# A change to a kernel

A Trainium2 kernel in raw Bass. Each change is traced through the code before it is run; then its result is given, and at the end why.

## The inputs

From the reference program:

~~~python
D_MODEL = 1024
BATCH = 1
SEQ = 128
DEPTH = 2
DEC_BATCH = 1
DEC_SEQ = 256
PAST_LEN = 128
GRID_W = 64
EPS = 1e-6
N_MOD = 6
POOL_GROUPS = 4
POOL_WINDOWS = (2, 4, 8, 16)
POOL_DIM = D_MODEL // 2
POOL_GROUP_DIM = POOL_DIM // POOL_GROUPS
ATT_HEADS = 4
ATT_QK_DIM = 64
ATT_V_DIM = 2 * ATT_QK_DIM
ATT_QK_TOTAL = ATT_HEADS * 2 * ATT_QK_DIM
ATT_DIM = ATT_HEADS * ATT_V_DIM
ROPE_BASE = 10000.0
Q_BLOCK = 128
SSD_DIM = D_MODEL // 2
SSD_HEAD_DIM = 64
SSD_HEADS = SSD_DIM // SSD_HEAD_DIM
SSD_GROUPS = 2
SSD_STATE = 128
SSD_CONV_W = 3
SSD_CHUNK = 128
SSD_XBC_DIM = SSD_DIM + 2 * SSD_GROUPS * SSD_STATE
MIX_DIM = POOL_DIM + ATT_DIM + SSD_DIM
IN_SIZES = (POOL_DIM, ATT_QK_TOTAL, ATT_QK_TOTAL, ATT_DIM, SSD_DIM, SSD_XBC_DIM, 2 * SSD_HEADS)
IN_DIM = sum(IN_SIZES)
FFN_DIM = ((8 * D_MODEL // 3 + 127) // 128) * 128
FFN_CONV_W = 3
kernel_name = 'hybrid_flow_prefix_trunk'
~~~

The reference program's inputs, by name, type and shape:

~~~text
x_prompt: float32 [1, 128, 1024]
x_sample: float32 [1, 256, 1024]
c: float32 [1, 1024]
cache_attn_k: float32 [1, 2, 128, 4, 2, 64]
cache_attn_v: float32 [1, 2, 128, 4, 128]
state_ssd: float32 [1, 2, 2, 8, 64, 128]
c_ctx: float32 [1024]
w_mod: float32 [2, 1024, 6144]
b_mod: float32 [2, 6144]
norm1_g: float32 [2, 1024]
w_in: float32 [2, 1024, 3600]
pool_w: float32 [2, 4, 128, 128]
pool_scale: float32 [2, 512]
att_lambda: float32 [2, 4, 64]
att_subln_g: float32 [2, 128]
ssd_conv_w: float32 [2, 3, 1024]
ssd_conv_b: float32 [2, 1024]
ssd_dt_bias: float32 [2, 2, 8]
ssd_A_log: float32 [2, 2, 8]
ssd_D: float32 [2, 8]
ssd_norm_g: float32 [2, 512]
w_gate: float32 [2, 1024, 3072]
b_gate: float32 [2, 3072]
w_branch: float32 [2, 1536, 1024]
w_out: float32 [2, 1024, 1024]
norm2_g: float32 [2, 1024]
ffn_w_up: float32 [2, 1024, 5632]
ffn_conv_w: float32 [2, 3, 5632]
ffn_conv_b: float32 [2, 5632]
ffn_w_down: float32 [2, 2816, 1024]
final_norm_g: float32 [1024]
~~~

## The kernel

This version passes the check below. Parts that the changes do not touch are left out, as marked.

~~~python
from contextlib import ExitStack
import numpy as np
import concourse.bass as bass
from concourse import mybir
F32 = mybir.dt.float32
F32R = mybir.dt.float32r
ALU = mybir.AluOpType
ACT = mybir.ActivationFunctionType
AX = mybir.AxisListType
P = 128
D = 1024
KT = D // P
DEPTH = 2
SEQ, LAT, PAST = 128, 256, 128
GRID_W = 64
EPS = 1e-6
CTX0 = LAT
# ... lines 18 to 20 left out
CHUNK0 = (0, P, CTX0)
NCH = 3
HEADS = 4
QK = 64
SCALE = QK ** -0.5
SSD_H, SSD_P, SSD_G = 8, 64, 2
# ... lines 27 to 34 left out
XBC, UU, QQ, KK, VV, ZZ, GATE, BRANCH, OUT, UP, DOWN = (
# ... lines 36 to 45 left out
DOWN_CUTS = ((0, 8), (8, 15), (15, FT))
# ... lines 47 to 52 left out
U_OF = {u: i for i, u in enumerate(UNITS)}
# ... lines 54 to 58 left out
MODT = 6 * KT
MOD_HEAD = 2 * KT
MOD_G2 = 5 * KT
PE_SCALE = (2, 4, 6)
# ... lines 63 to 67 left out
MIX0 = U_OF[(ZZ, 0, 0)]
# ... lines 69 to 105 left out
def mod_places():
    order = [*range(3 * KT), *range(4 * KT, MOD_G2), *range(3 * KT, 4 * KT), *range(MOD_G2, MODT)]
    tiles = [(l, m) for l in range(DEPTH) for m in order][MOD_HEAD:]
# ... lines 109 to 114 left out
    return dict(zip(units, tiles, strict=True))
# ... lines 116 to 122 left out
def stream_order():
    order = []
    for n in range(DEPTH * NU + MOD_LEAD):
        if n < DEPTH * NU:
            order.append((n // NU, "w", n % NU))
        l, u = divmod(n - MOD_LEAD, NU)
# ... lines 129 to 134 left out
for _u, (_k, _j, _c) in enumerate(UNITS):
    COLS[_u] = P * (DOWN_CUTS[_c][1] - DOWN_CUTS[_c][0]) if _k == DOWN else P * KT
PAR = {}
_at = 0
for _name, _n in (("n2g", KT), ("pscale", 4), ("subg", 1), ("li", 1), ("oml", 1),
                  ("cw", 24), ("cb", 8), ("ssdg", 4), ("ssdD", 4), ("bgate", 24), ("fw", 6 * FT), ("fb", 2 * FT),
                  ("dtb", 16), ("alog", 16), ("lam", 4 * QK), ("wdt", KT * 16), ("plw", 4 * P)):
# ... lines 142 to 145 left out
TAB = {}
_at = 0
for _name, _n in (("ident", P), ("eps", 1), ("sel", 16), ("ones", P), ("le", P), ("ge", P),
                  ("negf", P), ("negb", P), ("cos", LAT), ("sin", LAT), ("edge", 64)):
    TAB[_name] = (_at, _n)
# ... lines 151 to 164 stand in the diff
POOLING = (UU0 + 4, UU0 + 6, UU0 + 9, UU0 + 12)
Y_SLOTS = 2
SLOT_RMS = SLOT_Y + Y_SLOTS * NY + 1
Y_PARTS = ((0, 2), (2, 5), (5, 7))
GAP_PRODUCTS = 3
SLOT_SPLIT = U_OF[(GATE, 23, 0)] - MIX0
SLOT_RUNS = 5
ROW_SLOTS = (SLOT_Y - 2,) + tuple(SLOT_Y + Y_SLOTS * y + 1 for y in range(NY - 1))
def scan_task(s, lag=0):
    y_, rest = divmod(s - lag - SLOT_Y, Y_SLOTS)
# ... lines 175 to 177 left out
def count(l, per, i):
    return l * per + i + 1
class Steps:
    def __init__(self, eng, sem):
        self.eng, self.sem, self.n = eng, sem, 0
    def then(self, ins):
        ins.then_inc(self.sem, 1)
        self.n += 1
        self.eng.wait_ge(self.sem, self.n)
def tables():
    t = np.zeros((P, NTAB), np.float32)
    def put(name, a):
        at, n = TAB[name]
        t[:, at:at + n] = a
# ... lines 192 to 221 left out
def build(nc, wstream, whead, par, bias, tab, xs, xp, cvec, cvec_rows, kc, vc, st0, fng, y, newk, newv, news):
    ctx = ExitStack()
    with ctx:
        def sb(name, shape, dt=F32, where=ctx):
            return where.enter_context(nc.sbuf_tensor(name, shape, dt))
        def sem(name):
            return ctx.enter_context(nc.semaphore(name))
# ... lines 229 to 235 left out
        with ExitStack() as a:
# ... lines 237 to 240 left out
            ot = sb("ot", [P, HEADS, T], where=a)
# ... lines 242 to 258 left out
        with ExitStack() as a:
            head = sb("head", [P, MOD_HEAD, P * KT], where=a)
        sb("main_region", [P, 24 * T + 8 * T + 4 * T + 4 * UW + HEADS * T])
        with ExitStack() as a:
            qt = sb("qt", [P, HEADS, T], where=a)
# ... lines 264 to 270 stand in the diff
            hst = sb("hst", [P, 4, 4 * P], where=a)
            xw = sb("xw", [P, 4 * P], where=a)
            with ExitStack() as b:
                rst = sb("rst", [P, 4, T], where=b)
            ee = sb("ee", [P, 2, 4 * P], where=a)
# ... lines 276 to 294 left out
            runs = sb("runs", [P, P], where=a)
        cv = sb("cv", [P, 2, T])
# ... lines 297 to 299 left out
        sqa = sb("sqa", [P, T])
# ... lines 301 to 309 left out
        cs = sb("cs", [P, 2 * KT])
        csh = sb("csh", [P, 2 * KT])
        cst = sb("cst", [P, 2 * KT])
        bgh = sb("bgh", [P, 24])
        nlam = sb("nlam", [P, 1])
# ... lines 315 to 325 stand in the diff
        adt = sb("adt", [P, 48])
        with ExitStack() as a:
            lamt = sb("lamt", [P, 2, QK], where=a)
        sm = sb("sm", [P, 144])
        nac = sb("nac", [P, 48])
# ... lines 331 to 338 left out
        misc = ctx.enter_context(nc.psum_tensor("misc", [P, 512], F32))
        mix5 = ctx.enter_context(nc.psum_tensor("mix5", [P, 512], F32))
        mix6 = ctx.enter_context(nc.psum_tensor("mix6", [P, 512], F32))
        mix7 = ctx.enter_context(nc.psum_tensor("mix7", [P, 512], F32))
        dtc = gates[:, 13, :]
# ... lines 344 to 349 stand in the diff
        def prm_(name, i=0, n=1):
            at = PAR[name][0] + i
            return prm[:, at:at + n]
        wdt = prm_("wdt", 0, KT * 16).rearrange("p (k c) -> p k c", k=KT)
        def tab_(name):
            at, n = TAB[name]
            return tb[:, at:at + n]
        ident, ones, le, ge = (tab_(n) for n in ("ident", "ones", "le", "ge"))
# ... lines 358 to 438 left out
        nm_done = sem("nm_done")
        exp_done = sem("exp_done")
        a_done = sem("a_done")
        tr_done = sem("tr_done")
        at_done = sem("at_done")
        av_done = sem("av_done")
        o_done = sem("o_done")
        rooted = sem("rooted")
# ... lines 447 to 514 left out
        def _(sp):
            sp.dma_start(cs[:, :], cvec).then_inc(cs_in, 16)
            sp.dma_start(bm[:, :], bias).then_inc(cs_in, 16)
# ... lines 518 to 522 left out
            sp.dma_start(x[:, :, 0:LAT], xs).then_inc(x_in, 16)
            sp.dma_start(x[:, :, CTX0:T], xp).then_inc(x_in, 16)
# ... lines 525 to 547 left out
        def _(pool):
            step = Steps(pool, pool_step)
            nc.gpsimd.memset(cpad[:, :, :], 0.0).then_inc(zeroed, 1)
            def sum_square(j, n):
# ... lines 552 to 554 left out
                if j == 0:
                    nc.gpsimd.tensor_copy(sqa[:, :], th[:, 0, :]).then_inc(sq_sum, 1)
                else:
                    pool.wait_ge(sq_sum, POOLED_SQ * n + j)
                    nc.gpsimd.tensor_tensor(sqa[:, :], sqa[:, :], th[:, j % 2, :], ALU.add).then_inc(sq_sum, 1)
            def load_params(l):
                pool.dma_start(prm[:, :], par[l]).then_inc(par_in[l], 16)
            def load_cache(l):
                pool.dma_start(kt_[:, :, 0:PAST], kc[l]).then_inc(cache_in, 16)
                pool.dma_start(vv[:, 0, :], vc[l]).then_inc(cache_in, 16)
# ... lines 565 to 577 left out
            def pooling(l, j):
# ... lines 579 to 593 left out
                for (a, b), u0 in zip(SEGS, (ULAT, UCTX)):
# ... lines 595 to 599 left out
                    ins = nc.gpsimd.tensor_tensor(out[:, a:b], out[:, a:b], ut[:, j, u0:u0 + n], ALU.subtract)
# ... lines 601 to 621 left out
            for l in range(DEPTH):
# ... lines 623 to 628 left out
                for u in range(NU):
# ... lines 630 to 639 left out
                    if u == MIX0 + 8:
                        pool.wait_ge(qk_done, count(l, 2 * HEADS, 2 * HEADS - 1))
                        pool.dma_start(newk[l], kt_[:, :, PAST + CTX0:PAST + T]).then_inc(k_out, 16)
                        pool.wait_ge(v_in, count(l, NCH, NCH - 1))
                        pool.dma_start(newv[l], vv[:, 3, :]).then_inc(v_out, 16)
                    if u == MIX0 + SLOT_RUNS:
# ... lines 646 to 652 stand in the diff
                        for d in range(2):
                            pool.dma_start(hst[:, d, :], st0[l, d]).then_inc(state_in, 16)
                    if u == ENDS_OUT:
                        for d in range(2):
                            pool.wait_ge(ends_kept, count(l, 2, d))
                            pool.dma_start(news[l, d], ends[:, d, :]).then_inc(st_out, 16)
                    if u == MIX0 + SLOT_RMS:
                        for g in range(2):
                            pool.wait_ge(zsq_done, 2 * l + g + 1)
                            nc.gpsimd.tensor_tensor(rst[:, 2 * g, :], rst[:, 2 * g, :], rst[:, 2 * g + 1, :], ALU.add) \
                                .then_inc(zsq_sum, 1)
                    if BRANCH0 + 5 <= u < BRANCH0 + 9:
                        for j in (2 * (u - BRANCH0 - 5), 2 * (u - BRANCH0 - 5) + 1):
                            pool.wait_ge(gb_done, count(l, 24, KT + j))
                            nc.gpsimd.tensor_tensor(gates[:, j, :], gates[:, j, :], gates[:, KT + j, :], ALU.add) \
                                .then_inc(mg_done, 1)
                    if u == LATE_ROWS - 2:
                        pool.wait_ge(qk_done, count(l, 2 * HEADS, 2 * HEADS - 1))
# ... lines 671 to 687 left out
        def _(pe):
            mm = nc.tensor.matmul
            def mean_squares(l, i):
# ... lines 691 to 701 left out
                mm(mix5[:, B0:B1], ones, th[:, (KT - 1) % 2, B0:B1], start=False, stop=True).then_inc(misc_done, 1)
# ... lines 703 to 734 left out
            def scale_products(j):
                p = j // 2
                n, at = PE_SCALE.index(j), P * head_slots(p).index(KT + j)
# ... lines 738 to 816 left out
            def unit(l, u):
# ... lines 818 to 850 left out
                elif kind == DOWN:
                    g = G_OF[(DOWN, j)]
                    k0, k1 = DOWN_CUTS[part]
# ... lines 854 to 926 left out
            def time_transposes(l):
                misc_turn(l, M_DTT)
                for c in range(NCH):
                    last = mm(mz[:, 16 * c:16 * c + 16], dtc[0:32, CHUNK0[c]:CHUNK0[c] + P], tab_("sel")[0:32, :],
                              start=True, stop=True)
                last.then_inc(misc_done, 1)
            def cumulative(l):
# ... lines 934 to 939 left out
                mm(mz[:, 2 * n:4 * n], ones, adt[:, :], start=True, stop=True)
                pe.wait_ge(ada_done, l + 1)
                for c in range(NCH):
                    for d in range(2):
# ... lines 944 to 984 stand in the diff
                pe.wait_ge(cv_out, count(l, 8 + FT, 7))
                if c:
                    pe.wait_ge(xt_in, count(l, NCH, c - 1))
                else:
                    pe.wait_ge(o_done, count(l, NATT, NATT - 1))
                for j in range(4):
                    nc.tensor.transpose(mix5[:, P * j:P * j + P], xbc[:, j, tok], ident)
                for g in range(2):
                    nc.tensor.transpose(mix6[:, P * g:P * g + P], xbc[:, 4 + g, tok], ident)
                for g in range(2):
                    last = mm(mix6[:, P * (2 + g):P * (3 + g)], xbc[:, 4 + g, tok], xbc[:, 6 + g, tok],
                              start=True, stop=True)
                last.then_inc(xt_done, 1)
            def chunk_state(l, k):
# ... lines 999 to 1002 left out
                else:
                    pe.wait_ge(at_done, count(l, NATT, NATT - 1))
                for g in range(2):
                    last = mm(mix7[:, 2 * P * g:2 * P * g + 2 * P], bg[:, c, P * g:P * g + P],
                              xw[:, 2 * P * g:2 * P * g + 2 * P], start=True, stop=True)
                last.then_inc(cst_done, 1)
            def end_states(l):
                pe.wait_ge(xwe_done, 2 * (l + 1))
                for d, bank in enumerate((mix6, mix7)):
# ... lines 1012 to 1015 left out
            def scan_out(l, y_):
                c, g = divmod(y_, 2)
# ... lines 1018 to 1023 left out
                def term(i, n):
                    h = 4 * g + i
                    hs = slice(SSD_P * h, SSD_P * h + SSD_P)
                    ms = slice(P * i, P * i + P)
# ... lines 1028 to 1032 left out
                for i0 in (0, 2):
                    for n in range(nt):
                        for i in (i0, i0 + 1):
                            out = mix7[64 * (i % 2):64 * (i % 2) + 64, P * (i // 2):P * (i // 2) + P]
                            s_, m_ = term(i, n)
                            last = mm(out, s_, m_, start=(n == 0), stop=(n == nt - 1))
                last.then_inc(y_done, 1)
            def mixers(l, s):
                if 2 <= s < NATT + 2:
                    values(l, s - 2)
                if s < NATT:
                    scores(l, s)
                if 1 <= s < NATT + 1:
                    transposes(l, s - 1)
                if s == 0:
                    time_steps(l)
                if s == 1:
# ... lines 1050 to 1057 left out
                if SLOT_X <= s < SLOT_X + NCH:
                    if s == SLOT_X:
                        pe.wait_ge(exp_done, count(l, NATT, NATT - 1))
                    chunk(l, s - SLOT_X)
                if SLOT_A <= s < SLOT_A + 2:
                    pe.wait_ge(rooted, l + 1)
                    if s == SLOT_A:
                        pe.wait_ge(xt_in, count(l, NCH, NCH - 1))
                    else:
                        pe.wait_ge(on_done, count(l, HEADS, 1))
                    for i, bank in enumerate((mix5, mix6)):
                        for t in range(NCH):
                            last = nc.tensor.transpose(bank[:, CHUNK0[t]:CHUNK0[t] + P],
# ... lines 1071 to 1107 left out
        def _(act):
            af = nc.scalar.activation
            step = Steps(act, act_step)
            eps = tab_("eps")
            def hi(l, u):
                act.wait_ge(raw_in[raw_slot(u)], raw_value(l, u))
                if l * NU + u in BEHIND:
                    s = (l * NU + u) % NHL
                    act.wait_ge(joint_left, BEHIND.index(l * NU + u) + 1)
                    af(wh[:, s, 0:LEFT], raw[:, raw_slot(u), 0:LEFT], ACT.Copy).then_inc(hi_left, 1)
                    act.wait_ge(unit_used, l * NU + u - NHL + 1)
                    af(wh[:, s, LEFT:D], raw[:, raw_slot(u), LEFT:D], ACT.Copy).then_inc(hi_done, 1)
# ... lines 1120 to 1123 left out
                af(wh[:, s, 0:n], raw[:, raw_slot(u), 0:n], ACT.Copy).then_inc(hi_done, 1)
            def inv_rms(l, i, n):
                if i == 0 and l == 0:
                    act.wait_ge(misc_done, count(l, NMISC, i))
                    step.then(af(rs[:, :], mz, ACT.Ln, bias=eps, scale=1.0 / n))
                    af(rs[:, :], rs[:, :], ACT.Exp, scale=-0.5).then_inc(rs_ready, 1)
# ... lines 1130 to 1136 left out
                af(rs[:, A0:A1], rs[:, A0:A1], ACT.Exp, scale=-0.5).then_inc(rs_half, 1)
                act.wait_ge(misc_done, count(l, NMISC, i))
                step.then(af(rs[:, B0:B1], mix5[:, B0:B1], ACT.Ln, bias=eps, scale=1.0 / n))
                af(rs[:, B0:B1], rs[:, B0:B1], ACT.Exp, scale=-0.5).then_inc(rs_ready, 1)
            def high(l, full, dst, src):
                if full is not None:
                    act.wait_ge(h_full, count(l, NFULL, full))
                af(dst, src, ACT.Copy).then_inc(h_hi, 1)
# ... lines 1145 to 1148 left out
            def affine(b, scale, shift0, j):
                for v, (a0, a1) in enumerate(SEGS):
                    last = af(b[:, a0:a1], b[:, a0:a1], ACT.Identity, bias=mod[:, shift0 + j, v:v + 1],
                              scale=scale[:, j, v:v + 1])
                step.then(last)
            def transposed(j):
# ... lines 1155 to 1157 left out
                for half in range(2):
                    act.wait_ge(wt_done, 2 * n + half + 1)
                    af(wt[:, n % NWT, 4 * half:4 * half + 4, :].rearrange("p k c -> p (k c)"), wt_bank[half],
                       ACT.Copy).then_inc(wt_in, 1)
            def head_part(p):
# ... lines 1163 to 1166 left out
                af(part[:, 0:n], mix6[:, 0:n], ACT.Copy).then_inc(part_in, 1)
# ... lines 1168 to 1191 left out
            def prescale(l, nth):
                scale = sc2 if nth else sc1
# ... lines 1194 to 1202 left out
            def norm(l, nth):
                scale, shift0 = (sc2, 3 * KT) if nth else (sc1, 0)
# ... lines 1205 to 1220 left out
            def params(l):
# ... lines 1222 to 1225 left out
                af(wd[:, :, 0:16], wdt, ACT.Copy).then_inc(wd_hi, 1)
                act.wait_ge(lam_sum, l + 1)
                af(lams[:, 2:4], lams[:, 0:2], ACT.Exp).then_inc(lam_exp, 1)
            def row_tanh(n, rows, junk):
                act.wait_ge(crow_in, 16 * n)
                for v in range(2):
                    af(junk[:, v, :], rows[:, v, :], ACT.Tanh, scale=0.5).then_inc(crow_tanh, 1)
            def square(n, j):
# ... lines 1234 to 1236 left out
                af(th[:, j % 2, :], x[:, j, :], ACT.Square).then_inc(sq_done, 1)
            def evac(l, g):
# ... lines 1239 to 1254 left out
                elif kind == UU:
                    act.wait_ge(pads, l + 1)
                    af(ut[:, j, ULAT:ULAT + LAT], bank[:, 0:LAT], ACT.Copy)
                    af(ut[:, j, UCTX:UCTX + SEQ], bank[:, CTX0:T], ACT.Copy).then_inc(u_in, 1)
                elif kind in (QQ, KK):
                    dst = qt[:, j, :] if kind == QQ else kt_[:, j, PAST:PAST + T]
                    af(dst, bank[:, 0:T], ACT.Copy).then_inc(qk_in, 1)
                elif kind == VV:
                    af(vv[:, 1 + j, :], bank[:, :], ACT.Copy).then_inc(v_in, 1)
                elif kind == ZZ:
# ... lines 1265 to 1268 left out
                    af(th[:, j % 2, :], bank[:, 0:T], ACT.Tanh, scale=0.5).then_inc(z_tanh, 1)
                elif kind == GATE:
# ... lines 1271 to 1274 left out
                    af(gates[:, j, :], bank[:, 0:T], ACT.Tanh, bias=bgh[:, j:j + 1], scale=0.5).then_inc(g_done, 1)
            def conv_silu(l, g):
                kind, j = GROUPS[g]
                n = j if kind == XBC else 8 + j
                if kind == XBC or kind == UP and j % 2 == 0:
                    act.wait_ge(cv_done, count(l, NCONV, n))
                    b_ = j % 2
                    if kind == UP and j:
# ... lines 1283 to 1313 stand in the diff
                if s == 2:
                    act.wait_ge(dt_raw, l + 1)
                    step.then(af(dte[:, :], dte[:, :], ACT.Exp))
                    af(dte[:, :], dte[:, :], ACT.Ln, bias=1.0).then_inc(dt_log, 1)
                if s == 3:
                    act.wait_ge(sm_done, l + 1)
                    af(ede[:, :], sm[:, 48:144], ACT.Exp).then_inc(ede_done, 1)
                if s == SLOT_X:
                    act.wait_ge(k_out, 16 * (l + 1))
                    act.wait_ge(v_out, 16 * (l + 1))
                if SLOT_X <= s < SLOT_X + NCH:
                    c = s - SLOT_X
                    act.wait_ge(xt_done, count(l, NCH, c))
                    af(xt[:, c, :], mix5[:, :], ACT.Copy)
                    af(bg[:, c, :], mix6[:, :], ACT.Copy).then_inc(xt_in, 1)
                if s == SLOT_LN:
                    act.preload_act_table_set(LN_EXP)
                    act.wait_ge(dt_floor, l + 1)
                    af(dte[:, :], dte[:, :], ACT.Ln).then_inc(ln_done, 1)
                    act.wait_ge(o_done, count(l, NATT, NATT - 1))
                    step.then(af(oss[:, :], oss[:, :], ACT.Ln, bias=eps, scale=1.0 / P))
                    af(oss[:, :], oss[:, :], ACT.Exp, scale=-0.5).then_inc(ors_done, 1)
                if SLOT_A <= s < SLOT_A + 2:
                    for i, bank in enumerate((mix5, mix6)):
                        h = 2 * (s - SLOT_A) + i
                        act.wait_ge(ot_done, count(l, HEADS, h))
                        af(ot[:, h, :], bank[:, 0:T], ACT.Copy, scale=sg[:, 0:1]).then_inc(on_done, 1)
                if scan_task(s) is not None:
                    y_ = scan_task(s)
                    if y_ // 2 < 2:
                        if y_:
                            act.wait_ge(y_done, count(l, NY, y_ - 1))
                        else:
                            act.wait_ge(tr_done, count(l, NATT, NATT - 1))
                        for d, bank in enumerate(row_banks):
                            act.wait_ge(rows_in[d], 16 * count(l, NY, y_))
                            last = af(eb[:, d, :], bank[:, :], ACT.Exp)
                        last.then_inc(eb_done, 1)
                    act.wait_ge(d_done, count(l, NY, y_))
                    af(ee[:, :, :], ee[:, :, :], ACT.Exp).then_inc(e_done, 1)
                if s == SLOT_RMS - 1:
                    act.wait_ge(yz_done, count(l, NY, NY - 1))
                    act.wait_ge(y_done, count(l, NY, NY - 1))
                    for g in range(2):
                        af(rst[:, 2 * g:2 * g + 2, :], zz[:, 2 * g:2 * g + 2, :], ACT.Square).then_inc(zsq_done, 1)
                if s == SLOT_RMS + 1:
                    act.preload_act_table_set(LN_EXP)
                    for g, bank in enumerate(SUM_BANKS):
                        act.wait_ge(misc_done, count(l, NMISC, M_SSD + g))
                        af(rst[:, 2 * g, :], bank[:, 0:T], ACT.Ln, bias=eps, scale=0.5 / P).then_inc(z_ss, 1)
# ... lines 1364 to 1370 left out
            for j in range(KT):
                af(sq0[:, j, :], x[:, j, :], ACT.Square).then_inc(sq_done, 1)
            act.preload_act_table_set(LN_EXP)
            act.wait_ge(ones_in, 16)
            for l in range(DEPTH):
# ... lines 1376 to 1385 left out
                for u in range(NU):
# ... lines 1387 to 1393 left out
                    if ENDS_COPY <= u < ENDS_COPY + 2:
                        d = u - ENDS_COPY
                        act.wait_ge(ends_done, count(l, 2, d))
                        af(ends[:, d, :], (mix6, mix7)[d][:, :], ACT.Copy).then_inc(ends_kept, 1)
# ... lines 1398 to 1420 left out
                    if u == ENDS_KEEP:
                        act.wait_ge(h_lo, count(l, NSPLIT, SP_OP + 3))
                        af(bge[:, :], bg[:, 2, 0:2 * P], ACT.Copy)
                        af(xwe[:, 1, :], xt[:, 2, :], ACT.Copy).then_inc(xk_done, 1)
                    for g in done:
# ... lines 1426 to 1430 left out
                        if kind in (OUT, DOWN):
                            if j < KT - 1:
                                square(2 * l + (kind == DOWN), j)
                            if kind == DOWN and l + 1 == DEPTH and j < KT - 1:
# ... lines 1435 to 1437 left out
                                af(yt[:, j, :], x[:, j, :], ACT.Copy, scale=fg[:, j:j + 1]).then_inc(y_scaled, 1)
# ... lines 1439 to 1444 left out
                    if MIX0 <= u <= MIX0 + SLOT_RMS + 1:
                        s = u - MIX0
                        mixers(l, s)
                        if s == SLOT_SPLIT + 1:
                            act.wait_ge(on_done, HEADS * (l + 1))
# ... lines 1450 to 1461 left out
        def _(dve):
            ts, tt, stt = nc.vector.tensor_scalar, nc.vector.tensor_tensor, nc.vector.scalar_tensor_tensor
            step = Steps(dve, dve_step)
            def lo(l, u):
# ... lines 1466 to 1477 left out
                tt(wl[:, s, 0:n], raw[:, raw_slot(u), 0:n], wh[:, s, 0:n].bitcast(F32), ALU.subtract).then_inc(lo_done, 1)
            def low(l, i, dst, src, high_):
                dve.wait_ge(h_hi, count(l, NSPLIT, i))
                tt(dst, src, high_.bitcast(F32), ALU.subtract).then_inc(h_lo, 1)
# ... lines 1482 to 1485 left out
            def norm(l, nth):
                split0, shift0 = (SP_N2, 3 * KT) if nth else (SP_N1, 0)
                def full(j):
                    if j < 2:
                        dve.wait_ge(prescaled, 2 * norm_number(l, nth) + j + 1)
                        if j == 0:
                            dve.wait_ge(rs_half, norm_number(l, nth) + 1)
                            tt(ring[0][:, A0:A1], ring[0][:, A0:A1], rs[:, A0:A1], ALU.mult).then_inc(full_half, 1)
                            dve.wait_ge(rs_ready, 2 * l + nth + 1)
                            tt(ring[0][:, B0:B1], ring[0][:, B0:B1], rs[:, B0:B1], ALU.mult).then_inc(h_full, 1)
                            return
                        tt(ring[j], ring[j], rs[:, :], ALU.mult).then_inc(h_full, 1)
# ... lines 1498 to 1500 left out
                    tt(ring[j % 4], x[:, j, :], rs[:, :], ALU.mult).then_inc(h_full, 1)
# ... lines 1502 to 1517 left out
            def first_full(j):
                if j >= 4:
                    dve.wait_ge(h_lo, count(0, NSPLIT, SP_N1 + j - 4))
                tt(ring[j % 4], x[:, j, :], rs[:, :], ALU.mult).then_inc(h_full, 1)
# ... lines 1522 to 1548 left out
            def summed(lb, t0, t1):
                at = MODT * lb
# ... lines 1551 to 1557 left out
            def norm1_weight(l):
                at = DEPTH * MODT + l * KT
                return bm[:, at:at + KT]
            def row(v):
                dve.wait_ge(rows_made, v + 1)
                ts(crow[:, v, :], rows_ps[:, v, :], 2.0, None, ALU.mult).then_inc(crow_ready, 1)
# ... lines 1564 to 1571 left out
            def head_scale(p):
# ... lines 1573 to 1579 left out
                for t, tiles in ((0, [j0, j0 + 1]), (2, on_pe)):
                    if tiles:
                        a0, a1 = tiles[0], tiles[-1] + 1
# ... lines 1583 to 1588 left out
            def params(l):
# ... lines 1590 to 1592 left out
                nc.vector.reduce_sum(lams[:, 0:2], lamt[:, :, :], AX.X).then_inc(lam_sum, 1)
# ... lines 1594 to 1619 left out
            def conv_result(l, g):
# ... lines 1621 to 1629 left out
                else:
                    dve.wait_ge(cv_out, count(l, 8 + FT, 8 + j // 2))
                    dve.wait_ge(cv_done, count(l, NCONV, 8 + j))
                    tt(cv[:, 1, :], th[:, 0, :], cv[:, 1, :], ALU.mult).then_inc(h_full, 1)
            def rotate(l, kind, j):
                b = gates[:, 14 + (kind == KK), 0:LAT]
                dst = qt[:, j, 0:LAT] if kind == QQ else kt_[:, j, PAST:PAST + LAT]
                dve.wait_ge(qk_in, count(l, 2 * HEADS, j + HEADS * (kind == KK)))
# ... lines 1638 to 1641 left out
                tt(dst, dst, b, ALU.add).then_inc(qk_done, 1)
            def branch(l, g):
# ... lines 1644 to 1651 left out
                stt(out=gates[:, j, :], in0=gates[:, j, :], scalar=1.0, in1=acc[g % BANKS][:, 0:T],
                    op0=ALU.add, op1=ALU.mult).then_inc(gb_done, 1)
                if b == 2:
# ... lines 1655 to 1658 left out
                    tt(cv[:, j % 2, :], gates[:, jj, :], gates[:, j, :], ALU.add).then_inc(h_full, 1)
                    low_merged.append(jj)
            def update(l, g):
# ... lines 1662 to 1664 left out
                for v, (a0, a1) in enumerate(SEGS):
                    gate = g1h[:, j, v:v + 1] if kind == OUT else mod[:, 5 * KT + j, v:v + 1]
                    last = stt(out=x[:, j, a0:a1], in0=acc[g % BANKS][:, a0:a1], scalar=gate, in1=x[:, j, a0:a1],
                               op0=ALU.mult, op1=ALU.add)
# ... lines 1669 to 1672 left out
                        dve.wait_ge(x_new, KT * (n + 1))
                    else:
                        step.then(last)
                        dve.wait_ge(sq_sum, POOLED_SQ * (n + 1))
                    tt(th[:, j % 2, a0:a1], x[:, j, a0:a1], x[:, j, a0:a1], ALU.mult).then_inc(sq_last, 1)
# ... lines 1678 to 1698 stand in the diff
                if k:
                    dve.wait_ge(cst_done, count(l, 2, k - 1))
                else:
                    dve.wait_ge(wdc_done, l + 1)
                n = NCH * SSD_H
                w_ = wdc[:, n * d + SSD_H * c:n * d + SSD_H * c + SSD_H]
                tt(xw[:, :].rearrange("p (h q) -> p h q", h=SSD_H), xt[:, c, :].rearrange("p (h q) -> p h q", h=SSD_H),
                   w_.unsqueeze(2).to_broadcast([P, SSD_H, SSD_P]), ALU.mult).then_inc(xw_done, 1)
            def weighted_end(l, d):
                dve.wait_ge(xk_done, l + 1)
                at = (NCH * d + 2) * SSD_H
                if d:
                    dve.wait_ge(xwe_done, 2 * l + 1)
                tt(xwe[:, d, :].rearrange("p (h q) -> p h q", h=SSD_H), xwe[:, 1, :].rearrange("p (h q) -> p h q", h=SSD_H),
                   wdc[:, at:at + SSD_H].unsqueeze(2).to_broadcast([P, SSD_H, SSD_P]), ALU.mult).then_inc(xwe_done, 1)
            def enter_state(l, k):
# ... lines 1715 to 1718 left out
                step.then(tt(hst[:, 2 + k, :].rearrange("p (h q) -> p h q", h=SSD_H),
                             hst[:, d, :].rearrange("p (h q) -> p h q", h=SSD_H),
                             tot.unsqueeze(2).to_broadcast([P, SSD_H, SSD_P]), ALU.mult))
                tt(hst[:, 2 + k, :], hst[:, 2 + k, :], mix7[:, :], ALU.add).then_inc(st_done, 1)
            def decays(l, y_):
                c, g = divmod(y_, 2)
# ... lines 1725 to 1759 left out
            def mixers_a(l, s):
# ... lines 1761 to 1769 left out
                if s == 3:
# ... lines 1771 to 1776 left out
                    step.then(nc.vector.tensor_copy(runs[0:32 * NCH, :], mz[0:32 * NCH, 2 * P:3 * P]))
                    total = mz[:, 2 * n:4 * n].rearrange("p (c d h) -> p d c h", c=NCH, d=2)
                    for d in range(2):
                        last = tt(sm[:, 2 * n + n * d:3 * n + n * d].rearrange("p (c h) -> p c h", c=NCH), total[:, d],
                           sm[:, n * d:n * d + n].rearrange("p (c h) -> p c h", c=NCH), ALU.subtract)
                    last.then_inc(sm_done, 1)
                if SLOT_PW <= s < SLOT_PW + 4:
                    j = s - SLOT_PW
                    dve.wait_ge(misc_done, count(l, NMISC, M_PW + j))
                    ts(ut[:, j, 0:T], mz, prm_("pscale", j), None, ALU.mult).then_inc(op_done, 1)
# ... lines 1787 to 1791 left out
                if SLOT_S <= s < SLOT_S + 2:
                    enter_state(l, s - SLOT_S)
                if SLOT_S - 1 <= s < SLOT_S + 1:
                    weighted(l, s - SLOT_S + 1)
                if s == SLOT_LN + 1:
# ... lines 1797 to 1803 stand in the diff
                dve.wait_ge(ln_done, l + 1)
                for d in range(2):
                    last = tt(nac[:, 24 * d:24 * d + 24].rearrange("p (c h) -> p c h", c=NCH),
                              dte[:, :].rearrange("p (c h) -> p c h", c=NCH)[:, :, SSD_H * d:SSD_H * d + SSD_H],
                              sm[:, 24 * d:24 * d + 24].rearrange("p (c h) -> p c h", c=NCH), ALU.subtract)
                step.then(last)
            def chunk_weights(l):
                dve.wait_ge(ede_done, l + 1)
                for d in range(2):
                    last = tt(wdc[:, 24 * d:24 * d + 24].rearrange("p (c h) -> p c h", c=NCH),
# ... lines 1814 to 1816 left out
            def mixers_b(l, s):
                if s < NATT:
                    softmax_mix(l, s)
                if s in ROTATE_SLOTS:
                    i = ROTATE_SLOTS.index(s)
                    rotate(l, (QQ, KK)[i % 2], i // 2 + 1)
                if s == 2:
                    dve.wait_ge(dt_log, l + 1)
                    step.then(stt(out=dtt[:, :], in0=dtv[:, :], scalar=0.0, in1=dte[:, :], op0=ALU.max, op1=ALU.add))
                    ts(dte[:, :], dtt[:, :], TINY, None, ALU.max).then_inc(dt_floor, 1)
                    stt(out=adt[:, :].rearrange("p (c h) -> p c h", c=NCH), in0=dtt[:, :].rearrange("p (c h) -> p c h", c=NCH),
                        scalar=-1.0, in1=eal[:, :].unsqueeze(1).to_broadcast([P, NCH, 16]), op0=ALU.mult,
# ... lines 1829 to 1832 left out
                    for d in range(2):
                        at = slice(SSD_H * d, SSD_H * d + SSD_H)
# ... lines 1835 to 1854 left out
            ts(csh[:, :], cs[:, :], 0.5, None, ALU.mult).then_inc(cs_half, 1)
            dve.wait_ge(cs_tanh, 1)
            dve.wait_ge(zeroed, 1)
            stt(out=cpad[:, :, 0:2], in0=cst[:, :].rearrange("p (k v) -> p k v", v=2), scalar=1.0,
                in1=csh[:, :].rearrange("p (k v) -> p k v", v=2), op0=ALU.add, op1=ALU.mult).then_inc(cs_ready, 1)
            for l in range(DEPTH):
# ... lines 1861 to 1898 left out
                for u in range(NU):
# ... lines 1900 to 1927 left out
                    for g in done:
# ... lines 1929 to 1935 left out
                        if kind == ZZ:
                            dve.wait_ge(z_tanh, count(l, 4, j))
                            stt(out=zz[:, j, :], in0=th[:, j % 2, :], scalar=1.0, in1=acc[g % BANKS][:, 0:T],
                                op0=ALU.add, op1=ALU.mult).then_inc(z_done, 1)
# ... lines 1940 to 2010 left out
def kernel(**inputs):
# ... lines 2012 to 2019 left out
    for l in range(DEPTH):
# ... lines 2021 to 2034 left out
        for name, a in cols.items():
            at, n = PAR[name]
# ... lines 2037 to 2076 left out
    nk = res["out_newk_dram"].reshape(DEPTH, 2, QK, HEADS, SEQ).transpose(0, 4, 3, 1, 2)
    nv = res["out_newv_dram"].reshape(DEPTH, SEQ, HEADS, 2 * QK)
    ns = res["out_news_dram"].reshape(DEPTH, 2, P, SSD_H, SSD_P).transpose(0, 1, 3, 4, 2)
    return tuple(np.ascontiguousarray(a[None]) for a in (yt[CTX0:], yt[:LAT], nk, nv, ns))
~~~

## The check

Each version is built for the chip and then run in the instruction-level simulator with its race detector on. The run must end, and the outputs must be finite and agree with the reference within bounds. A version can fail by a data race, a semaphore race, a deadlock, NaN or inf, wrong values, a read of memory that it has not written, or a refusal by the build. The simulator fills memory that was never written with NaN and refuses most reads of bytes that still belong to an earlier tile.

## Change 1, to the kernel above

~~~diff
--- before.py
+++ after.py
@@ -151,14 +151,15 @@
     _at += _n
 NTAB = _at
 TAB_FIRST = TAB["le"][0]
-NATT = HEADS * NCH
+TASKS = tuple((h, chunks) for h in range(HEADS) for chunks in ((0,), (1, 2)))
+NATT = len(TASKS)
 NY = NCH * SSD_G
 NMISC = 11
 NCONV = 8 + 2 * FT
 M_DT, M_DTT, M_SM, M_PW, M_SSD, M_N2 = 1, 2, 3, 4, 8, 10
 S_TASKS = ((0, 0), (1, 1))
 ENDS_KEEP, ENDS_WEIGH, ENDS_COPY, ENDS_OUT = BRANCH0 + 7, (OUT0, OUT0 + 1), DOWN0 + 3, DOWN0 + 6
-ROTATE_SLOTS = (0, 1, 2, 3, 5, 6)
+ROTATE_SLOTS = (0, 1, 2, 3, 4, 5)
 SLOT_PW, SLOT_X, SLOT_A, SLOT_S, SLOT_Y = 4, 14, 17, 17, 19
 SLOT_LN = SLOT_X + 1
 SLOT_WDC = 7
@@ -264,7 +265,8 @@
             kt_ = sb("kt", [P, HEADS, PAST + T], where=a)
             vv = sb("vv", [P, 4, 4 * P], where=a)
             pr = sb("pr", [P, 2, 2, PAST + LAT], where=a)
-            at_ = sb("at", [P, 2, PAST + LAT], where=a)
+            at_ = sb("at", [P, 2 * (PAST + LAT) + P], where=a)
+            prc = sb("prc", [P, P], where=a)
         with ExitStack() as a:
             xt = sb("xt", [P, NCH, 4 * P], where=a)
             bg = sb("bg", [P, NCH, 4 * P], where=a)
@@ -315,11 +317,11 @@
         lams = sb("lams", [P, 4])
         sg = sb("sg", [P, 1])
         eal = sb("eal", [P, 16])
-        mxb = sb("mxb", [P, 2, 2])
-        nmb = sb("nmb", [P, 2, 2])
-        rsm = sb("rsm", [P, 2, 2])
-        oss = sb("oss", [P, NATT])
-        rcp = sb("rcp", [P, 3])
+        mxb = sb("mxb", [P, 2, 4])
+        nmb = sb("nmb", [P, 2, 4])
+        rsm = sb("rsm", [P, 2, 4])
+        oss = sb("oss", [P, HEADS * NCH])
+        rcp = sb("rcp", [P, 6])
         dtv = sb("dtv", [P, 48])
         dte = sb("dte", [P, 48])
         dtt = sb("dtt", [P, 48])
@@ -344,6 +346,20 @@
         head_bank = [(mix7, mix5)[p % 2][:, 8 * (p // 2):8 * (p // 2) + 8] for p in range(KT // 2)]
         wt_bank = (acc[3], misc[:, :])
         mz = misc[:, 0:T]
+        LAST = slice(3 * P, 4 * P)
+        def score_banks(t):
+            if t < 2:
+                return mix5[:, 0:PAST + LAT], mix6[:, 0:PAST + LAT]
+            return mix6[:, LAST], mix7[:, LAST]
+        def weight_tiles(i, t):
+            if t < 2:
+                return pr[:, i % 2, 0, :], pr[:, i % 2, 1, :]
+            return prc[:, :], at_[:, 2 * (PAST + LAT):]
+        def turned(i):
+            a0 = (PAST + LAT) * (i % 2)
+            return at_[:, a0:a0 + P * (3 if i % 2 == 0 else 4)]
+        def value_bank(t):
+            return mix5[:, LAST] if t < 2 else misc[:, LAST]
         SUM_BANKS = (misc, mix5)
         row_banks = (rowf, rowb)
         ring = [cv[:, 0, :], cv[:, 1, :], th[:, 0, :], th[:, 1, :]]
@@ -646,7 +662,7 @@
                         put_runs(l)
                     if u - MIX0 in ROW_SLOTS:
                         load_rows(l, ROW_SLOTS.index(u - MIX0))
-                    if u == MIX0 + NATT + 2:
+                    if u == MIX0 + SLOT_X:
                         pool.wait_ge(av_done, count(l, NATT, NATT - 1))
                         pool.wait_ge(k_out, 16 * (l + 1))
                         pool.wait_ge(v_out, 16 * (l + 1))
@@ -944,41 +960,43 @@
                         last = mm(mz[32 * c:32 * c + 32, 2 * P:3 * P], ada[:, c, d, :], tri[d], start=(d == 0), stop=(d == 1))
                 last.then_inc(misc_done, 1)
             def scores(l, i):
-                h, t = divmod(i, NCH)
-                nk, k0 = (PAST + LAT, 0) if t < 2 else (SEQ, PAST + CTX0)
-                if t == 0:
+                h, chunks = TASKS[i]
+                if i % 2 == 0:
                     pe.wait_ge(qk_done, count(l, 2 * HEADS, 2 * h + 1))
                 if i == 0:
                     pe.wait_ge(cache_in, 32 * (l + 1))
                 if i:
                     pe.wait_ge(exp_done, count(l, NATT, i - 1))
-                for m_, bank in enumerate((mix5, mix6)):
-                    q = slice(QK * m_, QK * m_ + QK)
-                    last = mm(bank[:, 0:nk], qt[q, h, CHUNK0[t]:CHUNK0[t] + P], kt_[q, h, k0:k0 + nk],
-                              start=True, stop=True)
+                for t in chunks:
+                    nk, k0 = (PAST + LAT, 0) if t < 2 else (SEQ, PAST + CTX0)
+                    for m_, out in enumerate(score_banks(t)):
+                        q = slice(QK * m_, QK * m_ + QK)
+                        last = mm(out, qt[q, h, CHUNK0[t]:CHUNK0[t] + P], kt_[q, h, k0:k0 + nk], start=True, stop=True)
                 last.then_inc(s_done, 1)
             def transposes(l, i):
-                n = 3 if i % NCH < 2 else 1
                 pe.wait_ge(a_done, count(l, NATT, i))
                 if i:
                     pe.wait_ge(at_done, count(l, NATT, i - 1))
                 elif l == 0:
                     pe.wait_ge(scale_ready, KT // 2)
-                for b in range(n):
+                for b in range(3):
                     last = nc.tensor.transpose(mix7[:, P * b:P * b + P], pr[:, i % 2, 0, P * b:P * b + P], ident)
+                if i % 2:
+                    last = nc.tensor.transpose(mix7[:, LAST], prc[:, :], ident)
                 last.then_inc(tr_done, 1)
             def values(l, i):
-                h, t = divmod(i, NCH)
+                h, chunks = TASKS[i]
                 if i == 0:
                     pe.wait_ge(v_in, count(l, NCH, NCH - 1))
                 pe.wait_ge(at_done, count(l, NATT, i))
                 pe.wait_ge(exp_done, count(l, NATT, min(i + 1, NATT - 1)))
                 if i:
                     pe.wait_ge(o_done, count(l, NATT, i - 1))
-                tiles = (0, 1, 2) if t < 2 else (3,)
-                for b, v in enumerate(tiles):
-                    last = mm(mix5[:, 3 * P:4 * P], at_[:, i % 2, P * b:P * b + P], vv[:, v, P * h:P * h + P],
-                              start=(b == 0), stop=(b == len(tiles) - 1))
+                for t in chunks:
+                    tiles = (0, 1, 2) if t < 2 else (3,)
+                    for b, v in enumerate(tiles):
+                        last = mm(value_bank(t), turned(i)[:, P * v:P * v + P], vv[:, v, P * h:P * h + P],
+                                  start=(b == 0), stop=(b == len(tiles) - 1))
                 last.then_inc(av_done, 1)
             def chunk(l, c):
                 tok = slice(CHUNK0[c], CHUNK0[c] + P)
@@ -1283,31 +1301,37 @@
                         act.wait_ge(h_full, count(l, NFULL, F_FF + j // 2 - 1))
                     af(th[:, b_, :], cv[:, b_, :], ACT.Tanh).then_inc(cv_tanh, 1)
             def probabilities(l, i):
-                nk = PAST + LAT if i % NCH < 2 else SEQ
                 act.wait_ge(nm_done, count(l, NATT, i))
                 if i >= 2:
                     act.wait_ge(tr_done, count(l, NATT, i - 2))
                     act.wait_ge(a_done, count(l, NATT, i - 2))
-                for m_, bank in enumerate((mix5, mix6)):
-                    last = af(pr[:, i % 2, m_, 0:nk], bank[:, 0:nk], ACT.Exp, bias=nmb[:, i % 2, m_:m_ + 1],
-                              scale=SCALE, accum_out=rsm[:, i % 2, m_:m_ + 1])
+                if i >= 2 and i % 2:
+                    act.wait_ge(av_done, count(l, NATT, i - 2))
+                n = 0
+                for t in TASKS[i][1]:
+                    for out, bank in zip(weight_tiles(i, t), score_banks(t)):
+                        last = af(out, bank, ACT.Exp, bias=nmb[:, i % 2, n:n + 1], scale=SCALE,
+                                  accum_out=rsm[:, i % 2, n:n + 1])
+                        n += 1
                 last.then_inc(exp_done, 1)
             def mixers(l, s):
                 if 1 <= s < NATT + 1:
                     i = s - 1
-                    n = P * (3 if i % NCH < 2 else 1)
                     act.wait_ge(tr_done, count(l, NATT, i))
                     if i >= 2:
                         act.wait_ge(av_done, count(l, NATT, i - 2))
-                    af(at_[:, i % 2, 0:n], mix7[:, 0:n], ACT.Copy).then_inc(at_done, 1)
+                    af(turned(i), mix7[:, 0:P * (3 if i % 2 == 0 else 4)], ACT.Copy).then_inc(at_done, 1)
                 if s < NATT:
                     probabilities(l, s)
                 if 2 <= s < NATT + 2:
                     i = s - 2
-                    h, t = divmod(i, NCH)
+                    h, chunks = TASKS[i]
                     act.wait_ge(av_done, count(l, NATT, i))
-                    af(ot[:, h, CHUNK0[t]:CHUNK0[t] + P], mix5[:, 3 * P:4 * P], ACT.Copy)
-                    af(cv[:, 1, 0:P], mix5[:, 3 * P:4 * P], ACT.Square, accum_out=oss[:, i:i + 1]).then_inc(o_done, 1)
+                    for t in chunks:
+                        af(ot[:, h, CHUNK0[t]:CHUNK0[t] + P], value_bank(t), ACT.Copy)
+                        last = af(cv[:, 1, 0:P], value_bank(t), ACT.Square,
+                                  accum_out=oss[:, NCH * h + t:NCH * h + t + 1])
+                    last.then_inc(o_done, 1)
                 if s == 0:
                     act.wait_ge(misc_done, count(l, NMISC, M_DT))
                     af(dtc[0:32, :], mz[0:32, :], ACT.Copy).then_inc(dt_in, 1)
@@ -1678,21 +1702,31 @@
                 if j < KT - 1:
                     last.then_inc(x_new, 1)
             def softmax_max(l, i):
-                nk = PAST + LAT if i % NCH < 2 else SEQ
                 dve.wait_ge(s_done, count(l, NATT, i))
-                nc.vector.reduce_max(mxb[:, i % 2, 0:1], mix5[:, 0:nk], AX.X)
-                step.then(nc.vector.reduce_max(mxb[:, i % 2, 1:2], mix6[:, 0:nk], AX.X))
+                n = 0
+                for t in TASKS[i][1]:
+                    for bank in score_banks(t):
+                        last = nc.vector.reduce_max(mxb[:, i % 2, n:n + 1], bank, AX.X)
+                        n += 1
+                step.then(last)
                 if i >= 2:
                     dve.wait_ge(exp_done, count(l, NATT, i - 2))
-                ts(nmb[:, i % 2, :], mxb[:, i % 2, :], -SCALE, None, ALU.mult).then_inc(nm_done, 1)
+                ts(nmb[:, i % 2, 0:n], mxb[:, i % 2, 0:n], -SCALE, None, ALU.mult).then_inc(nm_done, 1)
             def softmax_mix(l, i):
-                nk = PAST + LAT if i % NCH < 2 else SEQ
+                chunks = TASKS[i][1]
+                n = len(chunks)
                 dve.wait_ge(exp_done, count(l, NATT, i))
-                step.then(nc.vector.reciprocal(rcp[:, 0:2], rsm[:, i % 2, :]))
-                step.then(tt(rcp[:, 2:3], rcp[:, 1:2], nlam[:, :], ALU.mult))
-                p0, p1 = pr[:, i % 2, 0, 0:nk], pr[:, i % 2, 1, 0:nk]
-                step.then(ts(p1, p1, rcp[:, 2:3], None, ALU.mult))
-                stt(out=p0, in0=p0, scalar=rcp[:, 0:1], in1=p1, op0=ALU.mult, op1=ALU.add).then_inc(a_done, 1)
+                step.then(nc.vector.reciprocal(rcp[:, 0:2 * n], rsm[:, i % 2, 0:2 * n]))
+                for j in range(n):
+                    last = tt(rcp[:, 4 + j:5 + j], rcp[:, 2 * j + 1:2 * j + 2], nlam[:, :], ALU.mult)
+                step.then(last)
+                for j, t in enumerate(chunks):
+                    last = ts(weight_tiles(i, t)[1], weight_tiles(i, t)[1], rcp[:, 4 + j:5 + j], None, ALU.mult)
+                step.then(last)
+                for j, t in enumerate(chunks):
+                    p0, p1 = weight_tiles(i, t)
+                    last = stt(out=p0, in0=p0, scalar=rcp[:, 2 * j:2 * j + 1], in1=p1, op0=ALU.mult, op1=ALU.add)
+                last.then_inc(a_done, 1)
             def weighted(l, k):
                 c, d = S_TASKS[k]
                 dve.wait_ge(xt_in, count(l, NCH, c))
@@ -1797,7 +1831,7 @@
                     exponents(l)
                     dve.wait_ge(ors_done, l + 1)
                     o3 = ot[:, :, :].rearrange("p h (t d) -> p (h t) d", d=P)
-                    tt(o3, o3, oss[:, :].unsqueeze(2).to_broadcast([P, NATT, P]), ALU.mult).then_inc(rooted, 1)
+                    tt(o3, o3, oss[:, :].unsqueeze(2).to_broadcast([P, HEADS * NCH, P]), ALU.mult).then_inc(rooted, 1)
                 if scan_task(s) is not None:
                     decays(l, scan_task(s))
             def exponents(l):
~~~

### Trace

1. Hunks in order.
   - `TASKS` and `NATT`: 12 tasks become 8, even `(h,(0,))` and odd `(h,(1,2))`. `ROTATE_SLOTS` changes.
   - SBUF: `at_` is now flat with 896 columns, and `prc` of 128 is new.
   - `mxb`, `nmb` and `rsm` widen to 4 per parity, `oss` stays 12, `rcp` becomes 6.
   - Helpers: chunk 2 scores go to `mix6[384:512]` and `mix7[384:512]`, its values to `misc[384:512]`.
   - Pool: the load trigger moves from slot `NATT + 2` to `SLOT_X`.
   - PE: `scores`, `transposes`, `values`.
   - ACT: `probabilities`, the copy to `at_`, the output copies.
   - DVE: `softmax_max`, `softmax_mix`, and the broadcast over `HEADS * NCH`.

2. Do the counts match? Each of s, nm, exp, a, tr, at, av and o gets one increment per task, on the last instruction of its block. Layer 0 ends at 8 and layer 1 at 16. Printed waits use `count(l, NATT, ...)`. `exp_done(min(i + 1, 7))` is 8 for i = 6 and 7. The count question closes.

3. Are rotations early enough? Slots 0 and 1 rotate head 1, used by task 2. Slots 2 and 3 rotate head 2, used by task 4. Slots 4 and 5 rotate head 3, used by task 6. `scores` waits at each even i for `qk_done` 2h+2. `rotate` is called in index order, so this closes without a cycle.

4. Does the borrowed tail of `at_` collide? `turned` gives 0:384 for even i and 384:896 for odd i. The second chunk 2 weight tile is 768:896, which is also block 3 of `turned` for odd i.
   - exp(3) overwrites it after `av_done(1)`, the new odd wait.
   - mix(3) reads it before `a_done(3)`.
   - The `turned(3)` copy waits `tr_done(3)`, which follows `a_done(3)`.
   - `values` uses `P * v` with v = 3, giving 768:896.
   - `prc` is rewritten after `tr_done(i-2)`.
   The bytes are written before they are read and the reuse is ordered.

5. Small buffers: even tasks write and read two entries, odd tasks four. `rcp[:, 4:6]` holds the two lambda products, read after `step.then(last)`. Successive DVE tasks finish their reads at completion of `a_done`; `step.then` waits precede the dependent uses. `oss[:, NCH * h + t]` covers 0 to 11, matching `ot` viewed as `(h t)`. Values should be correct if no access collides.

6. Do PSUM flags spoil data? In `values`, chunk 1 finishes its three matmuls in `mix5` before chunk 2's single one in `misc`. The `mix6` score matmuls are each complete alone. The Trainium skill's PSUM page says a start clears bits over the bank, not data. No accumulation group is left open by these loops.

7. SBUF space: attention tiles grow by 256 columns, 1 KiB per partition. The enclosing reservations are among the left-out lines, so the total and the alias boundary cannot be formed. The verdict does not rest on it.

8. Now banks rather than bytes. The unchanged wait in `values`, `pe.wait_ge(exp_done, count(l, NATT, min(i + 1, NATT - 1)))`, keeps PE writes to `mix5[384:512]` away from reads of `mix5[0:384]`. `scores(s)` follows `values(s-2)`, which waits `o_done(s-3)`. ACT reads the output in slot s only after `probabilities(s)`, after `nm_done(s)`. So `mix5` is ordered as a whole bank.

9. Does `mix7` keep that? Take s = 1. PE runs `scores(1)`, whose last matmul writes `mix7[384:512]` and raises `s_done` to 2. PE next runs `transposes(0)`, writing `mix7[0:384]`. Its waits are `a_done` >= 1 and, at layer 0, `scale_ready`. DVE, after `s_done` >= 2, runs `softmax_max(1)`: reductions of `mix5`, `mix6`, `mix6[384:512]`, then `mix7[384:512]`. No wait in `transposes(0)` names `nm_done(1)` or any other completion of those reads. The only possible closure is `a_done(0)` coming after `softmax_max(1)` in DVE order.

10. Test that closure. `softmax_mix(s)` is in `mixers_b(s)`. The call of `softmax_max` is left out, but `mixers_b(2)` forms `adt`, which the cumulative matmuls read, and `mixers_a(3)` reads their result. Hence b(2) precedes a(3), so if the maximum of slot s sits in part a, mix(s-1) comes before max(s). Then `a_done(s-1)` does not cover the `mix7` read. At s = 3, 5 and 7, `transposes(s-1)` also waits only `at_done(s-2)`, an older event.

11. ACT adds a second pair. In slot 1 it copies `mix7[0:384]` after `tr_done(0)`, with no wait on `nm_done(1)`; DVE may then be reading `mix7[384:512]`. The PSUM page says two engines on one bank and quadrant at once collide even at disjoint columns, reads against reads included. The `probabilities(1)` read of `mix7` is later on ACT and after `tr_done(0)`, so that one is ordered against PE.

12. `misc` looks similar. At s = 5, `values(3)` writes `misc[384:512]` after `exp_done(4)`. DVE's slot 4 read `ts(ut[:, j, 0:T], mz, ...)` has no printed edge to it; `exp_done(4)` needs only `nm_done(4)`. At s = 5 and 7 ACT also reads `misc[384:512]` beside PW use. The `misc_turn` lines are left out, so this is weaker support.

13. The Pool trigger at `SLOT_X` = 14 still waits for `av_done` count 8, and attention ends at slot 9. `chunk` waits for the last `o_done`. No cycle appears.

14. Ranking: arithmetic, counts and byte reuse hold. The leading fault is the unordered same-bank pair on `mix7`, DVE maximum against PE transposes and ACT copy, with `misc` second. What remains uncertain is the left-out placement of `softmax_max` and whether the pairs are reported at bank granularity. The forecast is a PSUM bank conflict.

Verdict before the run: it fails with a data race (chance of passing: 36 in 100).

### Result

The version failed with a data race.

~~~text
PsumBankConflict: PSUM bank conflict (core 0): PE WRITE(mix6) and the earlier PE WRITE(mix6) both use PSUM bank 6, partitions 0-31, and nothing orders them: the earlier instruction is PE instruction #767 and engine PE is only synchronized with PE instructions through #725. PSUM collision: two Tensor Engine matmuls from different row tiles (stationary operands at SBUF partitions 64 and 0, tiling mode 64x128) write the same PSUM bank quadrant (partitions 0-127 and 0-127) without ordering. The PE array runs different row tiles of one tiling mode concurrently; on trn2 this is NRT error 1004 (PSUM_COLLISION) at 4 or more fp32 columns per matmul and silently wrong sums at 1-2 columns.
Prior Instruction I-2047 :  PE Matmult out=[dt.float32@mix6_set:[[512, 128], [1, 384]]] in=[dt.float32@kt_set+131072:[[2048, 64], [1, 384]], dt.float32@qt_set+98432:[[1536, 64], [1, 128]]] start_tensor_calc=True stop_tensor_calc=True tile_size=(64, 128) tile_position=(64, 0) 
Current Instruction I-2048 :  PE Matmult out=[dt.float32@mix6_set+384:[[512, 128], [1, 128]]] in=[dt.float32@kt_set+384:[[2048, 64], [1, 128]], dt.float32@qt_set+256:[[1536, 64], [1, 128]]] start_tensor_calc=True stop_tensor_calc=True tile_size=(64, 128) tile_position=(0, 0) 
~~~

## Trying a fix

The message names two PE writes to bank 6 in scores(1). I-2047 is chunk 1, m_ = 1: row tile 64, mix6[0:384]. I-2048 is chunk 2, m_ = 0: row tile 0, mix6+384. The added `return mix6[:, LAST], mix7[:, LAST]` puts both row tiles into one bank; queue order does not separate them. Each map needs its own bank: mix5 for m_ = 0, mix6 for m_ = 1. The value output held in mix5[384:512] must then leave before the next scores, so ACT has to evacuate it first. Merely swapping the two chunk 2 banks would leave DVE reading mix7 beside transposes. misc has a similar likely conflict. Chunk 2's values fit mix7[384:512], whose copy precedes them and which the next, even transposes leave free.

~~~diff
--- before.py
+++ after.py
@@ -351,5 +351,5 @@
             if t < 2:
                 return mix5[:, 0:PAST + LAT], mix6[:, 0:PAST + LAT]
-            return mix6[:, LAST], mix7[:, LAST]
+            return mix5[:, LAST], mix6[:, LAST]
         def weight_tiles(i, t):
             if t < 2:
@@ -360,5 +360,5 @@
             return at_[:, a0:a0 + P * (3 if i % 2 == 0 else 4)]
         def value_bank(t):
-            return mix5[:, LAST] if t < 2 else misc[:, LAST]
+            return mix5[:, LAST] if t < 2 else mix7[:, LAST]
         SUM_BANKS = (misc, mix5)
         row_banks = (rowf, rowb)
@@ -968,4 +968,6 @@
                 if i:
                     pe.wait_ge(exp_done, count(l, NATT, i - 1))
+                if i >= 2:
+                    pe.wait_ge(o_done, count(l, NATT, i - 2))
                 for t in chunks:
                     nk, k0 = (PAST + LAT, 0) if t < 2 else (SEQ, PAST + CTX0)
@@ -1316,12 +1318,4 @@
                 last.then_inc(exp_done, 1)
             def mixers(l, s):
-                if 1 <= s < NATT + 1:
-                    i = s - 1
-                    act.wait_ge(tr_done, count(l, NATT, i))
-                    if i >= 2:
-                        act.wait_ge(av_done, count(l, NATT, i - 2))
-                    af(turned(i), mix7[:, 0:P * (3 if i % 2 == 0 else 4)], ACT.Copy).then_inc(at_done, 1)
-                if s < NATT:
-                    probabilities(l, s)
                 if 2 <= s < NATT + 2:
                     i = s - 2
@@ -1333,4 +1327,12 @@
                                   accum_out=oss[:, NCH * h + t:NCH * h + t + 1])
                     last.then_inc(o_done, 1)
+                if 1 <= s < NATT + 1:
+                    i = s - 1
+                    act.wait_ge(tr_done, count(l, NATT, i))
+                    if i >= 2:
+                        act.wait_ge(av_done, count(l, NATT, i - 2))
+                    af(turned(i), mix7[:, 0:P * (3 if i % 2 == 0 else 4)], ACT.Copy).then_inc(at_done, 1)
+                if s < NATT:
+                    probabilities(l, s)
                 if s == 0:
                     act.wait_ge(misc_done, count(l, NMISC, M_DT))
~~~

Scores of each row tile now keep to one bank, DVE attention reads leave mix7, and attention leaves misc. Scores(s) waits for o_done(s-2), which ACT raises at the start of slot s after values(s-2), so the printed order has no cycle. The new risk is a left-out ACT wait before slot s on later PE work, or a hidden overlap of the enlarged at and prc with runs. Counts are unchanged, so passing is likelier than not. Chance of passing: 70 in 100.

The patched version failed with a data race.

~~~text
RaceCondition: Single-core race (core 0)
WRITE(cv) without proper synchronization with prior op WRITE(cv) which is Activation instruction #132, but this WRITE is only synchronized with Activation instructions through #127.
Prior Instruction I-9611 : ACT Activation out=[dt.float32@cv_set+384:[[768, 128], [1, 128]], dt.float32@oss_set+1:[[12, 128], [1, 1]]] in=[dt.float32@mix5_set+384:[[512, 128], [1, 128]], 0, 1, 0] func=ActivationFunctionType.Square 
Current Instruction I-9613 : ACT Activation out=[dt.float32@cv_set+384:[[768, 128], [1, 128]], dt.float32@oss_set+2:[[12, 128], [1, 1]]] in=[dt.float32@mix7_set+384:[[512, 128], [1, 128]], 0, 1, 0] func=ActivationFunctionType.Square  update:S[o_done]++1
~~~

### A second try, on top of the first

The bank conflict is gone: task 1 now reaches its output copies, where another fault, hidden behind the first, shows. I-9611 squares chunk 1 from mix5+384 into cv+384, that is cv[:, 1, 0:P], with its sum in oss+1. I-9613 squares chunk 2 from mix7+384 into the same 128 columns, with its sum in oss+2. Before the change one square per task wrote this scratch, and o_done, values and av_done ordered successive tasks. The added `for t in chunks:` puts two squares in an odd task with no wait between, so ACT is synchronized only through #127, not #132. The scratch row has 384 columns, so placing chunk t at P * t separates the two writes without another wait.

~~~diff
--- before.py
+++ after.py
@@ -1324,5 +1324,5 @@
                     for t in chunks:
                         af(ot[:, h, CHUNK0[t]:CHUNK0[t] + P], value_bank(t), ACT.Copy)
-                        last = af(cv[:, 1, 0:P], value_bank(t), ACT.Square,
+                        last = af(cv[:, 1, P * t:P * t + P], value_bank(t), ACT.Square,
                                   accum_out=oss[:, NCH * h + t:NCH * h + t + 1])
                     last.then_inc(o_done, 1)
~~~

The two squares of an odd task now write columns 128:256 and 256:384, and reuse by task i+2 follows o_done through PE's values and av_done. Even tasks keep 0:128. Row 1 of cv has room for all three, and its other printed users take the whole row, so their ordering should cover the added columns. Counts and space are unchanged. Later slots, layer 1 and the hidden SBUF overlap remain untested risks, so passing is likelier than not. Chance of passing: 72 in 100.

The patched version passed the check.

The second run confirms that the separate scratch columns remove the reported write pair; the patched version passed the check but was not run on a chip. The two patches cure both faults and keep the eight tasks. They add an order: scores from task 2 on now wait for the output copies of two tasks earlier. Moving chunk 2's values off `misc` was not tested alone, and the `misc` conflict was a guess at left-out lines.

## Why change 1 failed

The Trainium skill's PSUM page decides the first fault: different row tiles may not write one bank at the same time, and software must order them. Disjoint columns do not help. Before the change, one `scores` call wrote `mix5` from row tile 0 and `mix6` from row tile 64, one tile per bank.

The second rule: two ACT writes to the same bytes need a wait or an explicit drain that orders them in this check, even where the data is scratch.

A chip would be harmed too by the first: the page gives error 1004 at 4 or more fp32 columns, and these write 384 and 128. No printed line reads the squares left in `cv`, so the second is not shown to change an output.

The trace in hindsight. The forecast was right, but by a wrong cause. Steps 9 to 11 decided it with DVE reads of `mix7` against PE and ACT; the reported pair is two PE writes to `mix6`. Step 6 looked at those matmuls, "each complete alone", and tested only accumulation flags, never row tiles. Step 5 checked the small buffers but not the scratch output of the squares, where the second fault lay.

Step 12 is false: "`exp_done(4)` needs only `nm_done(4)`". `probabilities` also waits for `tr_done` and `a_done` of task 2.

Steps 10 and 12 rest on left-out lines: the `softmax_max` call and `misc_turn`. The results settle neither doubt. The patched version has neither pair, since its scores leave `mix7` and its values leave `misc`.

To carry over. When a change packs several matmuls into one quadrant of a PSUM bank, list for each its stationary operand's start partition and its tiling mode, and look for a wait or an explicit drain between any two from different row tiles of one tiling mode, even where their columns are disjoint. When it turns one instruction into a loop, check that its scratch output is not written twice without a wait.
